# A change to a kernel

A Trainium2 kernel in Tile. Each change is traced through the code before it is run; then its result is given, and at the end why.

## The inputs

From the reference program:

~~~python
D_MODEL = 1024
BATCH = 1
SEQ = 2048
DEPTH = 1
DEC_BATCH = 8
DEC_SEQ = 8
PAST_LEN = 16384
PAGE_SIZE = 128
N_META = 16
D_CONV = D_MODEL
CONV_W = 31
D_POOL = D_MODEL
POOL_WINDOWS = (2, 4, 8, 16)
N_POOL_GROUPS = len(POOL_WINDOWS)
POOL_GC = D_POOL // N_POOL_GROUPS
POOL_MAX = max(POOL_WINDOWS)
D_FF = ((8 * D_MODEL // 3 + 127) // 128) * 128
FFN_CONV_W = 3
D_IN = 2 * D_CONV + D_POOL + 2 * D_MODEL
EPS = 1e-6
kernel_name = "hybrid_conformer_pool_convffn_decoder_step"
_first_inputs = setup_inputs
_narrow_inputs = setup_inputs
~~~

The reference program's inputs, by name, type and shape:

~~~text
x_prompt: float32 [1, 2048, 1024]
x_sample: float32 [8, 8, 1024]
state_conv: float32 [1, 8, 30, 1024]
state_pool: float32 [1, 8, 15, 1024]
state_ffn: float32 [1, 8, 2, 5632]
meta_tokens: float32 [16, 1024]
norm1_g: float32 [1, 1024]
w_in: float32 [1, 1024, 5120]
conv_dw: float32 [1, 31, 1024]
conv_b: float32 [1, 1024]
ln_g: float32 [1, 1024]
ln_b: float32 [1, 1024]
w_conv_out: float32 [1, 1024, 1024]
w_pool: float32 [1, 4, 256, 256]
pool_scale: float32 [1, 1024]
w_out: float32 [1, 1024, 1024]
norm2_g: float32 [1, 1024]
w_up: float32 [1, 1024, 5632]
ffn_dw: float32 [1, 3, 5632]
w_down: float32 [1, 2816, 1024]
final_g: float32 [1024]
~~~

## The kernel

This version passes the check below. Parts that the changes do not touch are left out, as marked.

~~~python
import sys
from contextlib import ExitStack
import concourse.bass as bass
import concourse.tile as tile
from concourse import mybir
from concourse._compat import with_exitstack
F32 = mybir.dt.float32
F32R = mybir.dt.float32r
I32 = mybir.dt.int32
AF = mybir.ActivationFunctionType
ALU = mybir.AluOpType
P = 128
D = 1024
KC = D // P
F = 2816
FC = F // P
CW = 31
HC = CW - 1
WINS = (2, 4, 8, 16)
HP = 15
NS = 8
TS = 8
NSAMP = NS * TS
N_META = 16
SEQ = 2048
# ... lines 26 to 37 stand in the diff
O_N1, O_N2, O_FG, O_CB, O_LG, O_LB, O_PS, O_DW = 0, 8, 16, 24, 32, 40, 48, 56
O_FD = O_DW + KC * CW
# ... lines 40 to 63 stand in the diff
        self.log = {}
        self.ring = {}
    @staticmethod
    def span(ap):
        return ap.offset, ap.offset + 1 + sum((n - 1) * s for s, n in ap.ap[1:])
    def over(self, ap):
        lo, hi = self.span(ap)
        return [v for (a, b), v in self.log.get(ap.tensor.name, {}).items() if a < hi and lo < b]
    def ready(self, ap, eng=None):
        return max((v[0][0] + (LATE if v[0][1] != eng else 0.0) for v in self.over(ap)), default=0.0)
    def put(self, eng, cost, outs, ins, late=0.0):
# ... lines 75 to 84 left out
    def alloc(self, tag, bufs, ap):
        ring = self.ring.setdefault(tag, [])
        if len(ring) >= bufs:
            old = self.log.get(ring[-bufs], {})
            end = max((max(v) for v in old.values()), default=(0.0, ""))
            self.log.setdefault(ap.tensor.name, {})[self.span(ap)] = [end, (0.0, "")]
        ring.append(ap.tensor.name)
        return ap
class Unit:
# ... lines 94 to 99 stand in the diff
@with_exitstack
def trunk(ctx: ExitStack, tc: tile.TileContext, A, O):
    nc = tc.nc
    cpool = ctx.enter_context(tc.tile_pool(name="cpool", bufs=1))
# ... lines 104 to 110 stand in the diff
        uid[0] += 1
        return f"{s}_{uid[0]}"
    def S(cols, dt=F32, what="s"):
        assert cols <= S_COLS
        t = spool.tile([P, cols], dt, tag="s", name=nm(what))
        held.append(t)
        return t
    held = []
    def room(k):
        def ok():
            held[:] = [t for t in held if sys.getrefcount(t) > 3]
            return len(held) + k <= S_SLOTS - RESERVE
# ... lines 123 to 129 stand in the diff
            n *= d
        return n
    def tt(out, a, b, op):
        nc.vector.tensor_tensor(out=out, in0=a, in1=b, op=op)
        pace.put("dve", size(out) / 0.96 + 68 + 60 * (b.space == bass.MemoryType.PSUM), [out], [a, b])
    def stt(out, a, s, b, op0, op1):
        nc.vector.scalar_tensor_tensor(out=out, in0=a, scalar=s, in1=b, op0=op0, op1=op1)
        fixed = (68 if isinstance(s, float) else 129) + SMALL * (size(out) < 128)
        pace.put("dve", size(out) / 0.96 + fixed, [out], [a, b])
    def ts(out, a, s1, s2, op0, op1=None):
        if op1 is None:
            nc.vector.tensor_scalar(out=out, in0=a, scalar1=s1, scalar2=None, op0=op0)
        else:
            nc.vector.tensor_scalar(out=out, in0=a, scalar1=s1, scalar2=s2, op0=op0, op1=op1)
        pace.put("dve", size(out) / 1.92 + 130, [out], [a])
    def act(out, a, func, **kw):
        nc.scalar.activation(out, a, func, **kw)
        ptr = sum(not isinstance(v, float) for v in kw.values())
        pace.put("act", size(out) / 1.2 + 93 + 93 * ptr + 51 * (a.space == bass.MemoryType.PSUM), [out], [a])
    def pcopy(out, a):
        nc.gpsimd.tensor_copy(out, a)
        pace.put("pool", 220.0, [out], [a])
    def load(out, src):
        nc.sync.dma_start(out=out, in_=src)
        pace.put("dma", size(out) * P * 4 / 340.0, [out], [], late=2000.0)
    def store(dst, src):
        nc.sync.dma_start(out=dst, in_=src)
        pace.put("dma", size(src) * P * 4 / 340.0, [], [src], late=2000.0)
    def mm(out, lhsT, rhs, start, stop, rate=1.0):
        nc.tensor.matmul(out, lhsT=lhsT, rhs=rhs, start=start, stop=stop)
        pace.put("pe", size(out) * rate / 2.4 + 2.5, [out], [lhsT, rhs])
    cst = cpool.tile([P, NCST], F32, tag="cst", name="cst")
    half = cpool.tile([P, O_FD - O_LG], F32, tag="half", name="half")
    ones = cpool.tile([P, P], F32, tag="ones", name="ones")
    ahist = cpool.tile([P, KC, HC], F32, tag="ahist", name="ahist")
    phist = cpool.tile([P, KC, HP], F32, tag="phist", name="phist")
    hhist = [cpool.tile([P, KC, 2], F32R, tag=f"hhist{i}", name=f"hhist{i}") for i in range(2)]
    uhist = cpool.tile([P, 2 * FC, 2], F32, tag="uhist", name="uhist")
    def col(o):
# ... lines 169 to 208 stand in the diff
            wsplits[j] = Task(("w", j), w_split(j))
            wstate["split"] += 1
    def w_ahead(i, first):
        w_start(first)
        split_upto(min(i + SURE, first + LEAD - 1))
    def split_upto(i):
        for j in sorted(wsplits):
            if j <= i:
# ... lines 217 to 259 stand in the diff
        ts(q, m, 0.375, 1.25, ALU.mult, ALU.add)
        tt(q, q, m, ALU.mult)
        stt(r, q, 1.875, r, ALU.add, ALU.mult)
# ... lines 263 to 281 stand in the diff
            q = None
            if c < KC:
                s = yield from src(c)
                yield from room(1)
                q = S(n)
                act(q, s, AF.Square)
                del s
            if prev is not None:
                yield at(prev)
                if acc is None:
                    acc = prev
# ... lines 293 to 296 left out
    def x_load(b, c, c0=0, c1=None):
        c1 = WIDTHS[b] if c1 is None else c1
        x = S(c1 - c0)
        load(x, A["x"][c, :, COL0[b] + c0 : COL0[b] + c1])
        return x
    def staggered(first):
        prev = None
        for c in range(KC + 1):
            cur = None
            if c < KC:
                cur = first(c)
                if not isinstance(cur, tuple):
                    cur = yield from cur
            if prev:
                x, hi, lo = prev
                yield at(hi)
                tt(lo, x, hi.bitcast(F32), ALU.subtract)
# ... lines 314 to 333 stand in the diff
        yield from room(3)
        xs = [x_load(b, c) for c in range(2)]
        def src(c):
            x = xs.pop(0)
            if c + 2 < KC:
# ... lines 339 to 342 left out
    def h_make(b, last):
        while ("rstd1", b) not in R:
            yield "cond", lambda: ("rstd1", b) in R
        W, r = WIDTHS[b], R["rstd1", b]
        xs = []
        h = []
        R["h", b] = h
        def first(c):
            while len(xs) + c < min(c + AHEAD, KC):
                yield from room(1)
                xs.append(x_load(b, len(xs) + c))
            x = xs.pop(0)
            yield at(x)
            stt(x, x, col(O_N1 + c), r, ALU.mult, ALU.mult)
            yield from room(2)
            hi, lo = S(W, F32R), S(W, F32R)
            act(hi, x, AF.Copy)
            h.append((hi, lo))
            return x, hi, lo
        yield from staggered(first)
        if last:
            del R["rstd1", b]
    def past(b, key, c, rows, src, bufs):
        if NPB[b] == WIDTHS[b]:
            return None
        def pre():
            t = mpool.tile([P, NS, rows + TS], F32, tag=key, name=nm(key), bufs=bufs)
# ... lines 370 to 405 stand in the diff
        o = mpool.tile([P, NS, TS], F32, tag="sc", name=nm("sc"), bufs=KC)
        k = CW - 1
        act(o, s[:, :, k : k + TS], AF.Identity, scale=col(O_DW + c * CW + k), bias=col(O_CB + c))
        odd = mpool.tile([P, NS, TS], F32, tag="sc2", name=nm("sc2"), bufs=1)
        ts(odd, s[:, :, 1 : 1 + TS], col(O_DW + c * CW + 1), None, ALU.mult)
        yield at(o)
        for k in [0, *range(2, CW - 1)]:
            acc = odd if k % 2 else o
            stt(acc, s[:, :, k : k + TS], col(O_DW + c * CW + k), acc, ALU.mult, ALU.add)
            if k % 2:
                yield
        tt(o, o, odd, ALU.add)
        R["sc", c] = o
    def conv_pair(b, c):
# ... lines 420 to 431 stand in the diff
            k = CW - 1
            act(cv[:, :n], a[:, k : k + n], AF.Identity, scale=hcol(O_DW + cc * CW + k), bias=col(O_CB + cc))
            if n != WIDTHS[b]:
                act(cv[:, n:].rearrange("p (a c) -> p a c", a=NS), R.pop(("sc", cc)), AF.Copy)
            yield at(cv)
# ... lines 437 to 440 left out
    def conv_norm(b):
        W = WIDTHS[b]
# ... lines 443 to 447 left out
        acc = None
        for c in range(KC):
            cv = yield from sums(c)
            if c == 1:
                yield from room(1)
                acc = S(W)
                tt(acc, R["cv", b, 0], cv, ALU.add)
            elif c:
                tt(acc, acc, cv, ALU.add)
        yield at(acc)
        ps = rsums(acc, W)
        del acc
# ... lines 460 to 466 stand in the diff
            cv = R["cv", b, c]
            tt(cv, cv, mu, ALU.subtract)
            yield
# ... lines 470 to 476 stand in the diff
    def silu(b):
        W = WIDTHS[b]
        R["s", b] = []
        stage = {}
        for c in range(KC + 2):
            if c < KC:
                ok = lambda: R.get(("cvn", b), 0) > c
# ... lines 484 to 486 left out
                cv = R.pop(("cv", b, c))
# ... lines 488 to 492 left out
            if 0 < c <= KC:
                cv, t = stage.pop(c - 1)
                yield at(cv)
                stt(t, t, 1.0, cv, ALU.add, ALU.mult)
                hi, lo = S(W, F32R), S(W, F32R)
# ... lines 498 to 500 left out
            if c > 1:
                t, hi, lo = stage.pop(c - 2)
                yield at(hi)
                tt(lo, t, hi.bitcast(F32), ALU.subtract)
                R["s", b].append((hi, lo))
# ... lines 506 to 524 stand in the diff
            cur, step, L = u, 1, u.shape[-1]
            while step < WINS[g]:
                if len(u.shape) == 2:
                    nxt = S(L)
                else:
                    nxt = mpool.tile(list(u.shape), F32, tag="pu2", name=nm("uw"), bufs=2)
                lo = 2 * step - 1
                tt(nxt[..., lo:L], cur[..., lo:L], cur[..., lo - step : L - step], ALU.add)
                cur, step = nxt, 2 * step
# ... lines 534 to 542 left out
        if b == 0:
            e = mpool.tile([P, 16], F32, tag="e", name=nm("e"), bufs=2)
            tt(e, cur[:, HP : HP + 16], cst[:, O_IC + 16 * g : O_IC + 16 * g + 16], ALU.mult)
            tt(pf[:, :16], e, u[:, HP : HP + 16], ALU.subtract)
        hi, lo = S(W, F32R), S(W, F32R)
        act(hi, pf, AF.Copy)
        yield at(hi)
        tt(lo, pf, hi.bitcast(F32), ALU.subtract)
# ... lines 551 to 574 stand in the diff
        yield at(hi)
        tt(lo, q, hi.bitcast(F32), ALU.subtract)
        R.setdefault(("m", b), []).append((hi, lo))
    def x_again(b):
# ... lines 579 to 677 stand in the diff
        o = S(KC * HC).rearrange("p (a c) -> p a c", a=KC)
        act(o, ahist, AF.Copy, scale=0.5)
        store(O["conv_p"], o)
        store(O["pool_p"], phist)
        del o
        ok = lambda: R.get("uhist") == 2 * FC
        while not ok():
            yield "cond", ok
        store(O["ffn_p"], uhist)
    units = []
# ... lines 688 to 695 stand in the diff
            u.joined = True
    def add_task(name, gen, start=0, after=()):
# ... lines 698 to 711 stand in the diff
            ps = box.pop()
# ... lines 713 to 768 stand in the diff
            box = []
            def mmf(w):
# ... lines 771 to 788 stand in the diff
            if k == 2:
                mark["mid", b] = len(units)
# ... lines 791 to 901 stand in the diff
            add_task(("cv", b + 1), conv_norm(b + 1), after=[("sc", c) for c in range(KC)] if b + 1 == SBLK else ())
    add_task(("hist",), histories(), mark["WO", NBLK - 1])
    now = {"i": 0}
    def step(t, force=False):
        if not force and t.cond is not None and t.cond[0] != "at" and not t.cond[1]():
            return False
        t.cond = None
        try:
            y = next(t.gen)
        except StopIteration:
            t.done = True
            return True
        t.cond = y
        if force and y is not None and y[0] == "cond" and not y[1]():
            raise RuntimeError(f"{t.name} can't be forced")
        return True
    posts = []
    def wait(t):
        return t.cond[1] if t.cond is not None and t.cond[0] == "at" else 0.0
    def under_way():
# ... lines 922 to 928 stand in the diff
    def force(name):
        t = tasks[name]
        for other in t.after:
            force(other)
        free = pace.free
        while not t.done:
            if wait(t) <= free["dve"]:
# ... lines 936 to 938 left out
            if any(wait(o) <= free["dve"] and step(o) for o in live):
                continue
            o = min([t] + [o for o in live if free["dve"] < wait(o)], key=wait)
            free["dve"] = wait(o)
# ... lines 943 to 948 left out
    def drip():
        free = pace.free
        while free["dve"] < free["pe"] - SLACK:
# ... lines 952 to 955 left out
            if any(wait(t) <= free["dve"] and step(t) for t in live):
                continue
            soon = [t for t in live if free["dve"] < wait(t) < free["pe"] - SLACK]
            if not soon:
                break
            t = min(soon, key=wait)
            free["dve"] = wait(t)
            step(t)
# ... lines 964 to 977 stand in the diff
        i = 0
        while i < len(units):
            now["i"] = i
            e = i + 1
            while e < len(units) and units[e].joined:
                e += 1
            group = units[i:e]
            needs = [name for u in group for name in u.needs]
            flush(0 if group[0].wait or any(not tasks[name].done for name in needs) else 1)
            if i == 0:
                force(needs[0])
                act(half, cst[:, O_LG:O_FD], AF.Copy, scale=0.5)
# ... lines 990 to 996 stand in the diff
                    drip()
            for u in group:
                posts.append(Task("post", u.post()))
            if e < len(units):
# ... lines 1001 to 1007 left out
_OUTS = {
# ... lines 1009 to 1016 left out
def kernel(**inputs):
# ... lines 1018 to 1020 left out
    I = {k: np.asarray(v) for k, v in inputs.items()}
    def cols(v):
        return v.reshape(-1, P).T
# ... lines 1024 to 1032 left out
    samp = I["x_sample"].reshape(NSAMP, D)
# ... lines 1034 to 1038 left out
    cst = np.concatenate(
        [
            cols(I["norm1_g"][0]), cols(I["norm2_g"][0]), cols(I["final_g"]), cols(I["conv_b"][0]),
            cols(I["ln_g"][0]), cols(I["ln_b"][0]), cols(I["pool_scale"][0]),
            I["conv_dw"][0].reshape(CW, KC, P).transpose(2, 1, 0).reshape(P, KC * CW),
            I["ffn_dw"][0].reshape(3, 2 * FC, P).transpose(2, 1, 0).reshape(P, 2 * FC * 3),
# ... lines 1045 to 1052 left out
        "w_in": wtiles(I["w_in"][0]),
        "w_co": wtiles(I["w_conv_out"][0]),
        "w_out": wtiles(I["w_out"][0]),
        "w_up": wtiles(I["w_up"][0]),
        "w_dn": wtiles(I["w_down"][0]),
# ... lines 1058 to 1064 left out
    A = {k: nc.dram_tensor(f"in_{k}", v.shape, mybir.dt.from_np(v.dtype), kind="ExternalInput").ap() for k, v in arrays.items()}
    O = {k: nc.dram_tensor(f"out_{k}", s, F32, kind="ExternalOutput").ap() for k, s in _OUTS.items()}
# ... lines 1067 to 1084 left out
~~~

## The check

Each version is built for the chip and then run in the instruction-level simulator with its race detector on. The run must end, and the outputs must be finite and agree with the reference within bounds. A version can fail by a data race, a semaphore race, a deadlock, NaN or inf, wrong values, a read of memory that it has not written, or a refusal by the build. The simulator fills memory that was never written with NaN and refuses most reads of bytes that still belong to an earlier tile. Tile gives a tile its slot at its first write; tiles of one tag take their slots in the order in which the code first writes them, while other ready work may be reordered; a deadlock over slots is found when the kernel is built.

## Change 1, to the kernel above

~~~diff
--- before.py
+++ after.py
@@ -26,12 +26,11 @@
 NP_ALL = N_META + SEQ
 EPS = 1e-6
 MAGIC = float(0x5F3759DF)
-NBLK = 3
-SBLK = 2
+NBLK = 5
+SBLK = NBLK - 1
 TOT = NP_ALL + NSAMP
-_W = TOT // NBLK // 4 * 4
-WIDTHS = [_W + 4 * (i >= NBLK - (TOT - NBLK * _W) // 4) for i in range(NBLK)]
-assert sum(WIDTHS) == TOT and all(w % 4 == 0 for w in WIDTHS)
+WIDTHS = [424, 426, 426, 426, 426]
+assert sum(WIDTHS) == TOT and all(w % 2 == 0 for w in WIDTHS)
 COL0 = [sum(WIDTHS[:i]) for i in range(NBLK)]
 NPB = [w - (NSAMP if i == SBLK else 0) for i, w in enumerate(WIDTHS)]
 WMAX = max(WIDTHS)
@@ -40,24 +39,21 @@
 O_IC = O_FD + 2 * FC * 3
 O_ID = O_IC + 4 * 16
 NCST = O_ID + P
-S_SLOTS = 52
+S_SLOTS = 76
 S_COLS = max(HC + WMAX, WMAX + 2)
-W_BUFS = 4
-RAW_BUFS = 2
+W_BUFS = 5
+RAW_BUFS = 3
+PS_BUFS = 8
 F_GROUPS = (6, 5, 5, 6)
-LEAD = 4
+LEAD = W_BUFS
 SURE = 2
 LATE = 130.0
 AHEAD = 4
-RESERVE = 3
+RESERVE = 4
 SLACK = 200.0
 SMALL = 16
 JOIN = 3
-LAST_GROUPS = (8, 7, 7)
-OWN = 4
 POOL_ORDER = (1, 0, 3, 2)
-BOTH, FIRST, SECOND = (0, 1), (0,), (1,)
-SPLIT = (FIRST, SECOND)
 class Pace:
     def __init__(self):
         self.free = dict(pe=0.0, dve=0.0, act=0.0, pool=0.0, dma=0.0)
@@ -94,6 +90,11 @@
     def __init__(self, w, mm, post, needs, wait):
         self.w, self.mm, self.post, self.needs, self.wait = w, mm, post, needs, wait
         self.joined = False
+class Weight:
+    def __init__(self, key, src):
+        self.key, self.src, self.n = key, src, src.shape[1]
+        self.raw = self.hi = self.lo = None
+        self.known = self.again = False
 class Task:
     def __init__(self, name, gen):
         self.name, self.gen, self.done, self.cond, self.start, self.after = name, gen, False, None, 0, ()
@@ -104,7 +105,8 @@
     spool = ctx.enter_context(tc.tile_pool(name="spool", bufs=S_SLOTS))
     wpool = ctx.enter_context(tc.tile_pool(name="wpool", bufs=W_BUFS))
     mpool = ctx.enter_context(tc.tile_pool(name="mpool", bufs=2))
-    ppool = ctx.enter_context(tc.tile_pool(name="ppool", bufs=4, space=bass.MemoryType.PSUM))
+    ppool = ctx.enter_context(tc.tile_pool(name="ppool", bufs=PS_BUFS, space=bass.MemoryType.PSUM))
+    dpool = ctx.enter_context(tc.tile_pool(name="dpool", bufs=1, space=bass.MemoryType.DRAM))
     pace = Pace()
     uid = [0]
     def nm(s):
@@ -123,7 +125,7 @@
         if not ok():
             yield "room", ok
     def PSUM():
-        return pace.alloc("ps", 4, ppool.tile([P, 2, 512], F32, tag="ps", name=nm("ps")))
+        return pace.alloc("ps", PS_BUFS, ppool.tile([P, 512], F32, tag="ps", name=nm("ps")))
     def size(ap):
         n = 1
         for d in ap.shape[1:]:
@@ -169,40 +171,47 @@
         return cst[:, o : o + 1]
     def hcol(o):
         return half[:, o - O_LG : o - O_LG + 1]
-    def hw(b):
-        return WIDTHS[b] // 2
-    def cols(b, ts_):
-        return ts_[0] * hw(b), (ts_[-1] + 1) * hw(b)
-    def sb(ap, b, ts_):
-        c0, c1 = cols(b, ts_)
-        return ap[:, c0:c1].rearrange("p (a c) -> p a c", a=len(ts_))
-    def ps_of(ps, b, ts_, off=0):
-        return ps[:, : len(ts_), off : off + hw(b)]
     R = {}
     wq = []
+    kept = {}
     wsplits = {}
-    wstate = {"load": 0, "split": 0, "done": 0}
+    wstate = {"load": 0, "split": 0, "done": 0, "first": 0}
     def w_loads():
-        while wstate["load"] < min(len(wq), wstate["done"] + RAW_BUFS):
-            src, n = wq[wstate["load"]][:2]
-            raw = pace.alloc("raw", RAW_BUFS, wpool.tile([P, n], F32, tag="raw", name=nm("raw"), bufs=RAW_BUFS))
-            load(raw, src)
-            wq[wstate["load"]].append(raw)
+        while True:
+            i = wstate["load"]
+            if i >= min(len(wq), wstate["done"] + RAW_BUFS, wstate["first"] + LEAD):
+                break
+            q = wq[i]
+            n = q.n
+            q.raw = pace.alloc("raw", RAW_BUFS, wpool.tile([P, n], F32, tag="raw", name=nm("raw"), bufs=RAW_BUFS))
+            load(q.raw, q.src)
+            q.lo = pace.alloc("wl", W_BUFS, wpool.tile([P, n], F32R, tag="wl", name=nm("wl")))
+            q.known = q.key in kept
+            if q.known:
+                load(q.lo.bitcast(F32), kept[q.key])
             wstate["load"] += 1
     def w_split(i):
-        while len(wq[i]) < 3:
-            yield "cond", lambda: len(wq[i]) > 2
-        n, raw = wq[i][1], wq[i][2]
-        wh = pace.alloc("wh", W_BUFS, wpool.tile([P, n], F32R, tag="wh", name=nm("wh")))
-        wl = pace.alloc("wl", W_BUFS, wpool.tile([P, n], F32R, tag="wl", name=nm("wl")))
-        wq[i].append((wh, wl))
-        yield "at", max(pace.ready(wh), pace.ready(raw))
-        act(wh, raw, AF.Copy)
-        yield at(wh)
-        tt(wl, raw, wh.bitcast(F32), ALU.subtract)
+        q = wq[i]
+        while q.raw is None:
+            yield "cond", lambda: q.raw is not None
+        q.hi = pace.alloc("wh", W_BUFS, wpool.tile([P, q.n], F32R, tag="wh", name=nm("wh")))
+        yield "at", max(pace.ready(q.hi), pace.ready(q.raw))
+        act(q.hi, q.raw, AF.Copy)
+        if not q.known:
+            yield at(q.hi)
+            tt(q.lo, q.raw, q.hi.bitcast(F32), ALU.subtract)
+            if q.again:
+                stores.append(q)
+        q.raw = None
         wstate["done"] += 1
         w_loads()
+        if len(stores) > 1 or (stores and q.known):
+            p = stores.pop(0)
+            kept[p.key] = dpool.tile([P, p.n], F32, tag=f"keep_{len(kept)}", name=f"keep_{len(kept)}")
+            store(kept[p.key], p.lo.bitcast(F32))
+    stores = []
     def w_start(first):
+        wstate["first"] = first
         w_loads()
         while wstate["split"] < min(len(wq), first + LEAD):
             j = wstate["split"]
@@ -217,43 +226,35 @@
                 t = wsplits.pop(j)
                 while not t.done:
                     step(t, True)
-    def gemm(ps, w, pairs, rng, woff=0):
+    def gemm(ps, w, pairs, c0, c1, woff=0):
         wh, wl = w
         last = len(pairs) - 1
         for k, (xh, xl) in enumerate(pairs):
             w0 = woff + k * P
-            for i, (c0, c1) in enumerate(rng):
-                o = ps[:, i, : c1 - c0]
-                mm(o, wl[:, w0 : w0 + P], xh[:, c0:c1], k == 0, False)
-                mm(o, wh[:, w0 : w0 + P], xl[:, c0:c1], False, False)
-                mm(o, wh[:, w0 : w0 + P], xh[:, c0:c1], False, k == last)
+            o = ps[:, : c1 - c0]
+            mm(o, wl[:, w0 : w0 + P], xh[:, c0:c1], k == 0, False)
+            mm(o, wh[:, w0 : w0 + P], xl[:, c0:c1], False, False)
+            mm(o, wh[:, w0 : w0 + P], xh[:, c0:c1], False, k == last)
             yield
-    def rng(b, ts_, halo=0):
-        h = hw(b)
-        return [(t * h, (t + 1) * h + halo) for t in ts_]
     def at(ap):
         return "at", pace.ready(ap)
     def rsums(acc, n):
-        ps = PSUM()
-        k = 1 if n <= 512 else 2
-        for t in range(k):
-            mm(ps[:, t, : n // k], ones, acc[:, t * (n // k) : (t + 1) * (n // k)], True, True, 4.0)
-        return ps[:, :k, : n // k]
+        ps = PSUM()[:, :n]
+        mm(ps, ones, acc[:, :n], True, True, 4.0)
+        return ps
     def rstd_ps(src, n):
         acc = yield from sumsq(src, n)
         yield at(acc)
-        halves = 1 if n <= 512 else 2
-        h = n // halves
-        cuts = [(t, c) for t in range(halves) for c in [*range(0, h - P + 1, P)] + [h - P] * (h % P > 0)]
+        cuts = [*range(0, n - P + 1, P)] + [n - P] * (n % P > 0)
         k = len(cuts)
         ps = PSUM()
-        for j, (t, c) in enumerate(cuts):
-            mm(ps[:, 0, j : j + 1], acc[:, t * h + c : t * h + c + P], ones[:, :1], True, True, 64.0)
+        for j, c in enumerate(cuts):
+            mm(ps[:, j : j + 1], acc[:, c : c + P], ones[:, :1], True, True, 64.0)
         del acc
         yield at(ps)
         w = mpool.tile([P, 4, 6], F32, tag="rs", name=nm("rs"), bufs=3)
         v, r, m, q = (w[:, i, :k] for i in range(4))
-        ts(v, ps[:, 0, :k], EPS, None, ALU.add)
+        ts(v, ps[:, :k], EPS, None, ALU.add)
         ts(r.bitcast(I32), v.bitcast(I32), -0.5, MAGIC, ALU.mult, ALU.add)
         tt(m, r, r, ALU.mult)
         stt(m, m, -1.0, v, ALU.mult, ALU.mult)
@@ -263,19 +264,17 @@
         tt(m, r, r, ALU.mult)
         stt(m, m, -0.5, v, ALU.mult, ALU.mult)
         stt(r, m, 1.5, r, ALU.add, ALU.mult)
-        for j, (t, c) in enumerate(cuts):
-            mm(ps[:, t, c : c + P], w[:, 1, j : j + 1].to_broadcast([P, P]), cst[:, O_ID : O_ID + P], True, True, 4.0)
+        for j, c in enumerate(cuts):
+            mm(ps[:, c : c + P], w[:, 1, j : j + 1].to_broadcast([P, P]), cst[:, O_ID : O_ID + P], True, True, 4.0)
         yield at(ps)
-        return ps[:, :halves, :h]
+        return ps[:, :n]
     def rstd_of(src, n):
         ps = yield from rstd_ps(src, n)
         yield from room(1)
         out = S(n)
-        act(wide(out, ps), ps, AF.Copy)
+        act(out, ps, AF.Copy)
         yield at(out)
         return out
-    def wide(x, ps):
-        return x.rearrange("p (a c) -> p a c", a=ps.shape[1])
     def sumsq(src, n):
         acc, prev = None, None
         for c in range(KC + 1):
@@ -314,20 +313,21 @@
                 del x, hi, lo
             prev = cur
             yield
-    def norm1_first(ts_):
-        c0, c1 = cols(0, ts_)
-        xs = [x_load(0, c, c0, c1) for c in range(KC)]
+    def norm1_first():
+        xs = [x_load(0, c) for c in range(KC)]
         yield at(xs[0])
         def src(c):
             yield
             return xs[c]
-        r = yield from rstd_of(src, c1 - c0)
-        if ts_[0] == 0:
-            R["h", 0] = [(S(WIDTHS[0], F32R), S(WIDTHS[0], F32R)) for _ in range(KC)]
+        r = yield from rstd_of(src, WIDTHS[0])
+        h = R["h", 0] = []
         def first(c):
-            stt(xs[c], xs[c], col(O_N1 + c), r, ALU.mult, ALU.mult)
-            act(R["h", 0][c][0][:, c0:c1], xs[c], AF.Copy)
-            return xs[c], *(x[:, c0:c1] for x in R["h", 0][c])
+            x = xs[c]
+            stt(x, x, col(O_N1 + c), r, ALU.mult, ALU.mult)
+            hi, lo = S(WIDTHS[0], F32R), S(WIDTHS[0], F32R)
+            act(hi, x, AF.Copy)
+            h.append((hi, lo))
+            return x, hi, lo
         yield from staggered(first)
     def norm1_rstd(b):
         W = WIDTHS[b]
@@ -370,36 +370,27 @@
             load(t, A[src][c])
             R[key, c] = t
         return pre
-    def gate_post(b, c, ts_, ps):
-        if ts_[0] == 0:
-            R["t", b, c] = S(WIDTHS[b])
-        act(sb(R["t", b, c], b, ts_), ps_of(ps, b, ts_), AF.Tanh, scale=0.5)
+    def gate_post(b, c, ps):
+        W = WIDTHS[b]
+        R["t", b, c] = S(W)
+        act(R["t", b, c], ps[:, :W], AF.Tanh, scale=0.5)
         yield
-    def value_post(b, c, ts_, ps):
-        n, h, t = NPB[b], hw(b), R["t", b, c]
-        if ts_[0] == 0:
-            a = S(HC + n)
-            pcopy(a[:, :HC], ahist[:, c, :])
-            R["a", b, c] = [a, None, 0]
-        a = R["a", b, c][0]
-        if n == WIDTHS[b]:
-            stt(sb(a[:, HC:], b, ts_), sb(t, b, ts_), 1.0, ps_of(ps, b, ts_), ALU.add, ALU.mult)
-        else:
+    def value_post(b, c, ps):
+        W, n, t = WIDTHS[b], NPB[b], R.pop(("t", b, c))
+        a = S(HC + n)
+        pcopy(a[:, :HC], ahist[:, c, :])
+        stt(a[:, HC:], t[:, :n], 1.0, ps[:, :n], ALU.add, ALU.mult)
+        if n != W:
             s = R["sa", c]
-            stt(a[:, HC : HC + h], t[:, :h], 1.0, ps[:, 0, :h], ALU.add, ALU.mult)
-            stt(a[:, HC + h : HC + n], t[:, h:n], 1.0, ps[:, 1, : n - h], ALU.add, ALU.mult)
             new = t[:, n:].rearrange("p (a c) -> p a c", a=NS)
-            stt(new, new, 1.0, ps[:, 1, n - h : h].rearrange("p (a c) -> p a c", a=NS), ALU.add, ALU.mult)
+            stt(new, new, 1.0, ps[:, n:W].rearrange("p (a c) -> p a c", a=NS), ALU.add, ALU.mult)
             ts(s[:, :, HC:], new, 0.5, None, ALU.mult)
             store(O["conv_s"][c], s)
-            R["a", b, c][1] = 1
-        if ts_[-1] == 1:
-            pcopy(ahist[:, c, :], a[:, n : n + HC])
-            R["a", b, c][2] = 1
-            del R["t", b, c]
+        pcopy(ahist[:, c, :], a[:, n : n + HC])
+        R["a", b, c] = a
         yield
     def sample_conv(c):
-        ok = lambda: R.get(("a", SBLK, c), (0, 0, 0))[1]
+        ok = lambda: ("a", SBLK, c) in R
         while not ok():
             yield "cond", ok
         s = R.pop(("sa", c))
@@ -420,12 +411,12 @@
         n = NPB[b]
         both = []
         for cc in (c, c + 1):
-            ok = lambda cc=cc: R.get(("a", b, cc), (0, 0, 0))[2] and (n == WIDTHS[b] or ("sc", cc) in R)
+            ok = lambda cc=cc: ("a", b, cc) in R and (n == WIDTHS[b] or ("sc", cc) in R)
             while not ok():
                 yield "cond", ok
         yield from room(2)
         for cc in (c, c + 1):
-            a = R.pop(("a", b, cc))[0]
+            a = R.pop(("a", b, cc))
             cv = S(WIDTHS[b])
             R["cv", b, cc] = cv
             both.append((cc, a, cv))
@@ -460,7 +451,7 @@
         yield at(ps)
         yield from room(1)
         mu = S(W)
-        act(mu.rearrange("p (a c) -> p a c", a=2), ps, AF.Copy)
+        act(mu, ps, AF.Copy)
         def src(c):
             if c == 0:
                 yield at(mu)
@@ -470,7 +461,7 @@
             return cv
         ps = yield from rstd_ps(src, W)
         for c in range(KC):
-            cv = wide(R["cv", b, c], ps)
+            cv = R["cv", b, c]
             tt(cv, cv, ps, ALU.mult)
             R["cvn", b] = c + 1
             yield
@@ -506,19 +497,16 @@
                 del t, hi, lo
             yield
     def pool_post(b, c, ps):
-        W, h, n = WIDTHS[b], hw(b), NPB[b]
+        W, n = WIDTHS[b], NPB[b]
         samp = n != W
         g = c // 2
         u = S(HP + n)
         pcopy(u[:, :HP], phist[:, c, :])
+        act(u[:, HP:], ps[:, :n], AF.Copy)
         if samp:
             us = R.pop(("su", c))
-            act(u[:, HP : HP + h], ps[:, 0, :h], AF.Copy)
-            act(u[:, HP + h : HP + n], ps[:, 1, : n - h], AF.Copy)
-            act(us[:, :, HP:], ps[:, 1, n - h : h].rearrange("p (a c) -> p a c", a=NS), AF.Copy)
+            act(us[:, :, HP:], ps[:, n:W].rearrange("p (a c) -> p a c", a=NS), AF.Copy)
             store(O["pool_s"][c], us)
-        else:
-            act(sb(u[:, HP:], b, BOTH), ps_of(ps, b, BOTH), AF.Copy)
         pcopy(phist[:, c, :], u[:, n : n + HP])
         yield at(u)
         def window(u):
@@ -551,24 +539,24 @@
         R["p", b, c] = (hi, lo)
     def wp_post(b, c, ps):
         q = S(WIDTHS[b])
-        act(sb(q, b, BOTH), ps_of(ps, b, BOTH), AF.Copy, scale=hcol(O_PS + c))
+        act(q, ps[:, : WIDTHS[b]], AF.Copy, scale=hcol(O_PS + c))
         R["pb", b, c] = q
         yield
     def gb_post(b, c, ps):
         t = S(WIDTHS[b])
-        act(sb(t, b, BOTH), ps_of(ps, b, BOTH), AF.Tanh, scale=0.5)
+        act(t, ps[:, : WIDTHS[b]], AF.Tanh, scale=0.5)
         yield at(t)
         q = R["pb", b, c]
         stt(q, t, 1.0, q, ALU.add, ALU.mult)
     def ga_post(b, c, ps):
         t = S(WIDTHS[b])
-        act(sb(t, b, BOTH), ps_of(ps, b, BOTH), AF.Tanh, scale=0.5)
+        act(t, ps[:, : WIDTHS[b]], AF.Tanh, scale=0.5)
         R["ta", b, c] = t
         yield
     def co_post(b, c, ps):
         W = WIDTHS[b]
         t, q = R.pop(("ta", b, c)), R.pop(("pb", b, c))
-        stt(sb(t, b, BOTH), sb(t, b, BOTH), 1.0, ps_of(ps, b, BOTH), ALU.add, ALU.mult)
+        stt(t, t, 1.0, ps[:, :W], ALU.add, ALU.mult)
         stt(q, t, 0.5, q, ALU.mult, ALU.add)
         hi, lo = S(W, F32R), S(W, F32R)
         act(hi, q, AF.Copy)
@@ -579,99 +567,81 @@
         for c in range(KC):
             R["x1", b, c] = x_load(b, c)
         yield
-    def add_post(b, c, ts_, ps, key):
+    def add_post(b, c, ps, key):
         x = R["x1", b, c]
-        tt(sb(x, b, ts_), sb(x, b, ts_), ps_of(ps, b, ts_), ALU.add)
+        tt(x, x, ps[:, : WIDTHS[b]], ALU.add)
         if key:
-            for t in ts_:
-                R[key, b, t] = c + 1
+            R[key, b] = c + 1
         yield
-    def x_part(b, ts_, key):
-        c0, c1 = cols(b, ts_)
+    def x_part(b, key):
         def src(c):
-            ok = lambda: all(R.get((key, b, t), 0) > c for t in ts_)
+            ok = lambda: R.get((key, b), 0) > c
             while not ok():
                 yield "cond", ok
-            x = R["x1", b, c][:, c0:c1]
+            x = R["x1", b, c]
             yield at(x)
             return x
         return src
-    def norm2(b, ts_):
+    def norm2(b):
         W, n = WIDTHS[b], NPB[b]
-        c0, c1 = cols(b, ts_)
-        r = yield from rstd_of(x_part(b, ts_, "x1n"), c1 - c0)
-        if ts_[0] == 0:
-            R["h2", b] = []
+        r = yield from rstd_of(x_part(b, "x1n"), W)
+        R["h2", b] = []
         def first(c):
             yield from room(3)
-            t = S(c1 - c0)
-            stt(t, R["x1", b, c][:, c0:c1], col(O_N2 + c), r, ALU.mult, ALU.mult)
-            if ts_[0] == 0:
-                pair = S(W + 2, F32R), S(W + 2, F32R)
-                for i in range(2):
-                    pcopy(pair[i][:, :2], hhist[i][:, c, :])
-                R["h2", b].append(pair)
-            hi, lo = (x[:, 2 + c0 : 2 + c1] for x in R["h2", b][c])
+            t = S(W)
+            stt(t, R["x1", b, c], col(O_N2 + c), r, ALU.mult, ALU.mult)
+            pair = S(W + 2, F32R), S(W + 2, F32R)
+            for i in range(2):
+                pcopy(pair[i][:, :2], hhist[i][:, c, :])
+            R["h2", b].append(pair)
+            hi, lo = (x[:, 2:] for x in pair)
             act(hi, t, AF.Copy)
             return t, hi, lo
         yield from staggered(first)
-        if ts_[-1] == 1 and b + 1 < NBLK:
+        if b + 1 < NBLK:
             for c in range(KC):
                 for i in range(2):
                     pcopy(hhist[i][:, c, :], R["h2", b][c][i][:, n : n + 2])
-    def up_conv(b, m, ts_, ps, t):
-        W, h, n = WIDTHS[b], hw(b), NPB[b]
+    def up_conv(b, m, ps, t):
+        W, n = WIDTHS[b], NPB[b]
         w = [col(O_FD + 3 * m + k) for k in range(3)]
-        o = sb(t, b, ts_)
-        act(o, ps_of(ps, b, ts_, 2), AF.Copy, scale=w[2])
-        samp = n != W and ts_[-1] == 1
+        act(t, ps[:, 2 : 2 + W], AF.Copy, scale=w[2])
+        samp = n != W
         if samp:
             us = R.pop(("sf", m))
-            new = ps[:, len(ts_) - 1, 2 + n - h : 2 + h].rearrange("p (a c) -> p a c", a=NS)
-            act(us[:, :, 2:], new, AF.Copy)
+            act(us[:, :, 2:], ps[:, 2 + n : 2 + W].rearrange("p (a c) -> p a c", a=NS), AF.Copy)
         yield at(t)
-        stt(o, ps_of(ps, b, ts_, 1), w[1], o, ALU.mult, ALU.add)
-        stt(o, ps_of(ps, b, ts_, 0), w[0], o, ALU.mult, ALU.add)
+        o = t[:, :n]
+        stt(o, ps[:, 1 : 1 + n], w[1], o, ALU.mult, ALU.add)
+        stt(o, ps[:, 0:n], w[0], o, ALU.mult, ALU.add)
         if samp:
             o = t[:, n:].rearrange("p (a c) -> p a c", a=NS)
-            ts(o, us[:, :, 2:], w[2], None, ALU.mult)
             stt(o, us[:, :, 1 : 1 + TS], w[1], o, ALU.mult, ALU.add)
             stt(o, us[:, :, 0:TS], w[0], o, ALU.mult, ALU.add)
             store(O["ffn_s"][m], us)
-        if b == NBLK - 1 and ts_[-1] == 1:
-            act(uhist[:, m, :], ps[:, len(ts_) - 1, n - h : 2 + n - h], AF.Copy)
+            act(uhist[:, m, :], ps[:, n : 2 + n], AF.Copy)
             R["uhist"] = R.get("uhist", 0) + 1
-    def v_post(b, f, ts_, ps):
-        if ts_[0] == 0:
-            R["v", b, f] = S(WIDTHS[b])
-        yield from up_conv(b, f, ts_, ps, R["v", b, f])
-    def g_post(b, f, ts_, ps):
-        if ts_[0] == 0:
-            R["g", b, f] = S(WIDTHS[b])
-            R["f", b, f] = S(WIDTHS[b], F32R), S(WIDTHS[b], F32R)
-        t, v = R["g", b, f], R["v", b, f]
-        yield from up_conv(b, FC + f, ts_, ps, t)
-        c0, c1 = cols(b, ts_)
-        t, v = t[:, c0:c1], v[:, c0:c1]
+    def v_post(b, f, ps):
+        R["v", b, f] = S(WIDTHS[b])
+        yield from up_conv(b, f, ps, R["v", b, f])
+    def g_post(b, f, ps):
+        W = WIDTHS[b]
+        t, v = S(W), R.pop(("v", b, f))
+        hi, lo = R["f", b, f] = S(W, F32R), S(W, F32R)
+        yield from up_conv(b, FC + f, ps, t)
         act(t, t, AF.Gelu_apprx_tanh)
         yield at(t)
         tt(v, v, t, ALU.mult)
-        hi, lo = (x[:, c0:c1] for x in R["f", b, f])
         act(hi, v, AF.Copy)
         yield at(hi)
         tt(lo, v, hi.bitcast(F32), ALU.subtract)
-        if ts_[-1] == 1:
-            del R["v", b, f], R["g", b, f]
-    def final(b, ts_):
-        c0, c1 = cols(b, ts_)
-        r = yield from (rstd_ps if b == NBLK - 1 and ts_[-1] == 1 else rstd_of)(x_part(b, ts_, "x2n"), c1 - c0)
+    def final(b):
+        r = yield from (rstd_ps if b == NBLK - 1 else rstd_of)(x_part(b, "x2n"), WIDTHS[b])
         for c in range(KC):
-            x = R["x1", b, c][:, c0:c1]
-            o = wide(x, r) if len(r.shape) == 3 else x
-            stt(o, o, col(O_FG + c), r, ALU.mult, ALU.mult)
-            store(O["y"][c, :, COL0[b] + c0 : COL0[b] + c1], x)
-            if ts_[-1] == 1:
-                del R["x1", b, c]
+            x = R.pop(("x1", b, c))
+            stt(x, x, col(O_FG + c), r, ALU.mult, ALU.mult)
+            store(O["y"][c, :, COL0[b] : COL0[b] + WIDTHS[b]], x)
+            del x
             yield
     def histories():
         yield from room(1)
@@ -688,8 +658,8 @@
     tasks = {}
     order = []
     mark = {}
-    def W(src):
-        wq.append([src, src.shape[1]])
+    def W(key, src):
+        wq.append(Weight(key, src))
         return len(wq) - 1
     def join(first):
         for u in units[first + 1 :]:
@@ -698,14 +668,14 @@
         tasks[name] = t = Task(name, gen)
         t.start, t.after = start, after
         order.append(t)
-    def std_unit(w, pairs, b, ts_, post, needs=(), wait=False, halo=0, pre=None, drop=None):
+    def std_unit(w, pairs, b, post, needs=(), wait=False, halo=0, pre=None, drop=None):
         box = []
         def mmf(w):
             if pre:
                 pre()
             ps = PSUM()
             box.append(ps)
-            yield from gemm(ps, w, pairs(), rng(b, ts_, halo))
+            yield from gemm(ps, w, pairs(), 0, WIDTHS[b] + halo)
             if drop:
                 del R[drop]
         def after():
@@ -713,56 +683,19 @@
             yield at(ps)
             yield from post(ps)
         units.append(Unit(w, mmf, after, needs, wait))
-    def gate(b, c, w, nd, ts_=BOTH):
-        std_unit(w, lambda: R["h", b], b, ts_, lambda ps: gate_post(b, c, ts_, ps), nd)
-    def value(b, c, w, nd, ts_=BOTH, drop=False):
-        std_unit(
-            w, lambda: R["h", b], b, ts_, lambda ps: value_post(b, c, ts_, ps), nd,
-            pre=past(b, "sa", c, HC, "st_conv", 3), drop=("h", b) if drop else None,
-        )
-    def w_gate(c):
-        return W(A["w_in"][KC + c])
-    def w_value(c):
-        return W(A["w_in"][c])
-    def G_first(own):
-        halves = [(("h1", 0, FIRST),), (("h1", 0, SECOND),)]
-        ws = [w_gate(0), w_value(0), w_gate(1)]
-        for ts_, nd in zip(SPLIT, halves):
-            i = len(units)
-            gate(0, 0, ws[0], nd, ts_)
-            value(0, 0, ws[1], nd, ts_)
-            join(i)
-            gate(0, 1, ws[2], nd, ts_)
-        n0, n1 = halves[1], (("h1", 1),)
-        value(0, 1, w_value(1), n0)
-        for c in range(2, KC):
-            both = c >= own
-            w = w_gate(c)
-            gate(0, c, w, n0)
-            if both:
-                gate(1, c, w, n1)
-            w = w_value(c)
-            value(0, c, w, n0)
-            if both:
-                value(1, c, w, n1)
-        for c in range(own):
-            gate(1, c, w_gate(c), n1)
-            value(1, c, w_value(c), n1, drop=c == own - 1)
-    def G(b, nd):
-        i = len(units)
-        gate(b, 0, w_gate(0), nd)
-        value(b, 0, w_value(0), nd)
-        gate(b, 1, w_gate(1), nd)
-        join(i)
-        value(b, 1, w_value(1), nd)
-        for c in range(2, KC):
-            gate(b, c, w_gate(c), nd)
-            value(b, c, w_value(c), nd, drop=c == KC - 1)
     def in_unit(b, part, c, post, nd, pre=None, drop=None):
         std_unit(
-            W(A["w_in"][part * KC + c]), lambda: R["h", b], b, BOTH, lambda ps: post(b, c, ps), nd, pre=pre, drop=drop
+            W(("in", part * KC + c), A["w_in"][part * KC + c]), lambda: R["h", b], b, lambda ps: post(b, c, ps), nd,
+            pre=pre, drop=("h", b) if drop else None,
         )
-    def PG(b, nd, ga):
+    def G(b, nd, drop):
+        i = len(units)
+        for c in range(KC):
+            in_unit(b, 1, c, gate_post, nd)
+            in_unit(b, 0, c, value_post, nd, past(b, "sa", c, HC, "st_conv", 3), drop and c == KC - 1)
+        for u in units[i + 1 : i + JOIN]:
+            u.joined = True
+    def PG(b, nd, joined):
         def zp(c):
             in_unit(b, 2, c, pool_post, nd, past(b, "su", c, HP, "st_pool", 3))
         def wp(g):
@@ -771,18 +704,18 @@
                 for d in range(2):
                     ps = PSUM()
                     box.append(ps)
-                    yield from gemm(ps, w, [R["p", b, 2 * g + k] for k in range(2)], rng(b, BOTH), d * 2 * P)
+                    yield from gemm(ps, w, [R["p", b, 2 * g + k] for k in range(2)], 0, WIDTHS[b], d * 2 * P)
                 for k in range(2):
                     del R["p", b, 2 * g + k]
             def post():
                 for d in range(2):
                     yield from wp_post(b, 2 * g + d, box.pop(0))
-            units.append(Unit(W(A["w_pool"][g]), mmf, post, nd, True))
-        i = len(units)
+            units.append(Unit(W(("pool", g), A["w_pool"][g]), mmf, post, nd, True))
+        mark["PG", b] = i = len(units)
         zs = [c for g in POOL_ORDER for c in (2 * g, 2 * g + 1)]
         for k in range(3):
             zp(zs[k])
-        if b:
+        if joined:
             join(i)
         zp(zs[3])
         for k, g in enumerate(POOL_ORDER):
@@ -791,111 +724,105 @@
             if 0 < k < 3:
                 zp(zs[2 * k + 2])
                 zp(zs[2 * k + 3])
-            elif k and ga:
+            elif k:
                 in_unit(b, 3, 0, ga_post, nd)
                 in_unit(b, 3, 1, ga_post, nd)
             wp(g)
             for c in (2 * g, 2 * g + 1):
                 in_unit(b, 4, c, gb_post, nd)
-        if ga:
-            for c in range(2, KC):
-                in_unit(b, 3, c, ga_post, nd, drop=("h", b) if c == KC - 1 else None)
-    def C(b, nd, ga):
+        for c in range(2, KC):
+            in_unit(b, 3, c, ga_post, nd, drop=c == KC - 1)
+    def C(b):
         mark["C", b] = len(units)
         for c in range(KC):
-            if ga:
-                in_unit(b, 3, c, ga_post, nd, drop=("h", b) if c == KC - 1 else None)
             std_unit(
-                W(A["w_co"][c]), lambda: R["s", b], b, BOTH, lambda ps, c=c: co_post(b, c, ps), (("s", b),),
+                W(("co", c), A["w_co"][c]), lambda: R["s", b], b, lambda ps, c=c: co_post(b, c, ps), (("s", b),),
                 drop=("s", b) if c == KC - 1 else None,
             )
-            if not ga and c == 2:
+            if c == 2:
                 join(mark["C", b])
-    def WO(b, parts):
+    def WO(b):
         mark["WO", b] = len(units)
-        for ts_ in parts:
-            for c in range(KC):
-                std_unit(
-                    W(A["w_out"][c]), lambda: R["m", b], b, ts_,
-                    lambda ps, c=c, ts_=ts_: add_post(b, c, ts_, ps, "x1n"), (("x", b),), wait=c == 0,
-                    drop=("m", b) if ts_ == parts[-1] and c == KC - 1 else None,
-                )
-    def up(b, m, w, nd, ts_=BOTH):
+        for c in range(KC):
+            std_unit(
+                W(("out", c), A["w_out"][c]), lambda: R["m", b], b, lambda ps, c=c: add_post(b, c, ps, "x1n"),
+                (("x", b),), wait=c == 0, drop=("m", b) if c == KC - 1 else None,
+            )
+    def up(b, m):
         f = m % FC
         std_unit(
-            w, lambda: R["h2", b], b, ts_, lambda ps: (g_post if m >= FC else v_post)(b, f, ts_, ps), nd, halo=2,
-            pre=past(b, "sf", m, 2, "st_ffn", 3) if ts_[-1] == 1 else None,
-            drop=("h2", b) if m == 2 * FC - 1 and ts_[-1] == 1 else None,
+            W(("up", m), A["w_up"][m]), lambda: R["h2", b], b, lambda ps: (g_post if m >= FC else v_post)(b, f, ps),
+            (("h2", b),), halo=2, pre=past(b, "sf", m, 2, "st_ffn", 3), drop=("h2", b) if m == 2 * FC - 1 else None,
         )
-    def w_up(m):
-        return W(A["w_up"][m])
-    def DN(b, f0, f1, parts=(BOTH,)):
+    def DN(b, f0, f1):
         first = len(units)
-        for ts_ in parts:
-            for c in range(KC):
-                def after(ps, c=c, ts_=ts_):
-                    yield from add_post(b, c, ts_, ps, "x2n" if f1 == FC else None)
-                    if c == KC - 1 and ts_[-1] == 1:
-                        for f in range(f0, f1):
-                            del R["f", b, f]
-                std_unit(
-                    W(A["w_dn"][c][:, f0 * P : f1 * P]), lambda: [R["f", b, f] for f in range(f0, f1)],
-                    b, ts_, after, (), c == 0,
-                )
-                if f1 == FC and c + 1 == JOIN and ts_ == parts[0]:
-                    join(first)
-    def FF(b, parts, last_parts):
-        mark["FF", b] = len(units)
-        ws = [w_up(0), w_up(FC), w_up(1)]
-        for ts_ in parts:
-            i = len(units)
-            for m, w in zip((0, FC, 1), ws):
-                up(b, m, w, (("h2", b, ts_),), ts_)
-            join(i)
-        nd = (("h2", b, parts[-1]),)
+        for c in range(KC):
+            def after(ps, c=c):
+                yield from add_post(b, c, ps, "x2n" if f1 == FC else None)
+                if c == KC - 1:
+                    for f in range(f0, f1):
+                        del R["f", b, f]
+            std_unit(
+                W(("dn", c, f0), A["w_dn"][c][:, f0 * P : f1 * P]), lambda: [R["f", b, f] for f in range(f0, f1)],
+                b, after, (), c == 0,
+            )
+            if f1 == FC and c + 1 == JOIN:
+                join(first)
+    def FF(b, late):
+        mark["FF", b] = i = len(units)
+        for m in (0, FC, 1):
+            up(b, m)
+        join(i)
         f0, pend = 0, None
-        groups = LAST_GROUPS if b == NBLK - 1 else F_GROUPS
-        for gs in groups:
+        for gs in F_GROUPS:
             for f in range(f0, f0 + gs):
                 if f > 1:
-                    up(b, f, w_up(f), nd)
+                    up(b, f)
                 if f:
-                    up(b, FC + f, w_up(FC + f), nd)
+                    up(b, FC + f)
                 if f == f0 and pend:
                     DN(b, *pend)
                     pend = None
             pend = (f0, f0 + gs)
             f0 += gs
         mark["up_end", b] = len(units)
-        DN(b, *pend, last_parts)
-    G_first(OWN)
-    PG(0, (("h1", 0, SECOND),), True)
-    parts = {0: SPLIT, NBLK - 1: SPLIT}
+        if late:
+            return pend
+        DN(b, *pend)
+    H1 = lambda b: (("h1", b),)
+    H1B = lambda b: (("h1b", b),)
+    G(0, H1(0), False)
+    PG(0, H1(0), False)
+    mark["G", 1] = len(units)
+    G(1, H1(1), False)
+    PG(1, H1(1), False)
     for b in range(NBLK):
-        if b:
-            PG(b, (("h1b", b),), False)
-        C(b, (("h1b", b),), b > 0)
-        WO(b, parts.get(b, (BOTH,)))
-        if 0 < b < NBLK - 1:
+        if b > 1:
+            PG(b, H1B(b), True)
+        C(b)
+        WO(b)
+        if b == NBLK - 1:
+            DN(b - 1, *late)
+        elif b:
             mark["G", b + 1] = len(units)
-            G(b + 1, (("h1", b + 1),))
-        FF(b, parts.get(b, (BOTH,)), SPLIT if b == NBLK - 1 else (BOTH,))
-    add_task(("h1", 0, FIRST), norm1_first(FIRST))
-    add_task(("h1", 0, SECOND), norm1_first(SECOND))
+            G(b + 1, H1(b + 1), True)
+        else:
+            mark["G", 2] = len(units)
+        late = FF(b, b == NBLK - 2)
+    add_task(("h1", 0), norm1_first())
     for b in range(NBLK):
         if b + 1 < NBLK:
             add_task(("r1", b + 1), norm1_rstd(b + 1), mark["WO", b] if b else 2)
-            add_task(("h1", b + 1), h_make(b + 1, False), mark["WO", b] if b else 0, [("r1", b + 1)])
+            add_task(("h1", b + 1), h_make(b + 1, b == 0), mark["WO", b] if b else 8, [("r1", b + 1)])
         if b == 0:
             add_task(("cv", 0), conv_norm(0))
-        add_task(("s", b), silu(b), mark["mid", b] if b else mark["C", 0] - 2, [("cv", b)])
+        add_task(("s", b), silu(b), mark["mid", b] if b > 1 else mark["C", b] - 8, [("cv", b)])
         add_task(("x", b), x_again(b), mark["WO", b])
-        for ts_ in parts.get(b, (BOTH,)):
-            add_task(("h2", b, ts_), norm2(b, ts_))
-        for ts_ in SPLIT if b == NBLK - 1 else (BOTH,):
-            add_task(("y", b, ts_), final(b, ts_))
+        add_task(("h2", b), norm2(b))
+        add_task(("y", b), final(b))
         if b + 1 < NBLK:
-            add_task(("h1b", b + 1), h_make(b + 1, True), mark["up_end", b], [("r1", b + 1)])
+            if b:
+                add_task(("h1b", b + 1), h_make(b + 1, True), mark["up_end", b], [("r1", b + 1)])
             if b + 1 == SBLK:
                 for c in range(KC):
                     add_task(("sc", c), sample_conv(c))
@@ -922,7 +849,7 @@
         posts[:] = [t for t in posts if not t.done]
         for j in [j for j in wsplits if wsplits[j].done]:
             del wsplits[j]
-        quiet = any(mark["WO", b] <= now["i"] < mark["FF", b] + 2 for b in parts)
+        quiet = any(mark["WO", b] <= now["i"] < mark["FF", b] + 2 for b in (0, NBLK - 1))
         ws = [wsplits[j] for j in sorted(wsplits)]
         rest = [t for t in order if not t.done and t.start <= now["i"]]
         return posts + ws + [t for t in rest if not (quiet and t.name[0] in ("cv", "sc"))]
@@ -964,14 +891,16 @@
     with tc.manual_schedule():
         nc.gpsimd.memset(ones, 1.0 / D)
         act(ahist[:, 0, :1], ones[:, :1], AF.Gelu_apprx_tanh)
-        step(tasks["h1", 0, FIRST], True)
+        step(tasks["h1", 0], True)
         w_start(0)
         load(cst, A["cst"])
-        step(tasks["h1", 0, SECOND], True)
         nc.gpsimd.memset(ahist, 0.0)
         nc.gpsimd.memset(phist, 0.0)
         for i in range(2):
             nc.gpsimd.memset(hhist[i].bitcast(F32), 0.0)
+        last = {q.key: i for i, q in enumerate(wq)}
+        for i, q in enumerate(wq):
+            q.again = last[q.key] > i
         oldest = [u.w for u in units]
         for i in reversed(range(len(units) - 1)):
             oldest[i] = min(oldest[i], oldest[i + 1])
@@ -990,7 +919,7 @@
             w_ahead(max(u.w for u in group), oldest[i])
             for name in needs:
                 force(name)
-            turns = [u.mm(wq[u.w][3]) for u in group]
+            turns = [u.mm((wq[u.w].hi, wq[u.w].lo)) for u in group]
             while turns:
                 turns = [t for t in turns if next(t, turns) is not turns]
                 if len(group) > 1:
~~~

### Trace

1. Hunks in order.
- Constants: `NBLK = 5`, `WIDTHS = [424, 426, 426, 426, 426]`, S_SLOTS 76, W_BUFS 5, RAW_BUFS 3, PS_BUFS 8, LEAD 5.
- `Weight` class; `ppool` gets 8 bufs of `[P, 512]`; new DRAM `dpool`.
- `w_loads`/`w_split`: tag "wl" allocated at load time; the low part is stored to `kept` and reloaded through `q.lo.bitcast(F32)`.
- `gemm`, `rsums`, `rstd_ps`, and all posts: one column range instead of two halves.
- `up_conv`: sample `ts` with `w[2]` removed; prompt taps limited to `:n`.
- Unit order: G0, PG0, G1, PG1, then the loop; the last DN of block 3 moves after WO(4).
- Task starts changed; `q.again` set.

2. Widths. 424 + 4·426 = 2128 = 16 + 2048 + 64. NPB[4] = 362. The widest matmul is 426 + 2 = 428 columns, inside one bank; 8 tiles fill 8 banks. In `rstd_ps`, n = 426 gives cuts 0, 128, 256, 298, so k = 4 ≤ 6, and 298 + 128 = 426. F32R moving widths go from multiples of 2 (354 and 356 with halo) to 424, 426, 428, still even.

3. SBUF per partition. S_COLS = 456, 1824 bytes = 57·32; 76 slots = 138624. The passing version had WMAX 712, 742·4 = 2968 padded to 2976, 52 slots = 154752. Weight tiles are at most 1024 columns, 4096 bytes: new raw 3 + wh 5 + wl 5 = 53248; old 2 + 4 + 4 = 40960. New 191872 against old 195712, so the total shrinks.

4. The unit list. The loop: b = 0 issues C, WO, FF(0). b = 1 issues C, WO, G(2), FF(1). b = 2 issues PG(2), C, WO, G(3), FF. b = 3 returns `late`; b = 4 issues PG(4), C, WO, DN(3, 16, 22), FF(4). `mark["mid", b]` exists for b > 1. `h_make(1, True)` deletes rstd1 after its one use; h1b is added for blocks 2, 3, 4 only. `R["h", 0]` and `R["h", 1]` are dropped at the end of their PG. History order: `ahist`, `phist` are updated in block order 0, 1, 2, 3, 4. `hhist` is updated at the end of `norm2(b)`, forced before FF(b), ahead of `norm2(b+1)`, which needs WO(b+1). Consistent.

5. `up_conv` values. `act(t, ps[:, 2 : 2 + W], scale=w[2])` writes all W columns; for the sample part this is w2 times `ps[:, 2+n : 2+W]`, equal to the removed `ts` on `us[:, :, 2:]`. The prompt taps no longer touch `t[:, n:]`. `uhist` takes `ps[:, n : n+2]`, the last two prompt columns with halo 2. Correct; `samp` holds only for block 4, so the count reaches 44.

6. Slot order of "wl". The tile is allocated at load, under `i < first + LEAD` = first + 5 with 5 bufs, so weight i−5 < `oldest`, and its units have already been issued. Known weights are first written at load (DMA), unknown ones at split. Can a known weight i+1 be written before unknown weight i? Yes, at G1 or similar boundaries (e.g. the last unknown ga weight of PG0 followed by known G1 weights). Live "wl" tiles always lie in [first, first+5), at most five, so a free slot exists whichever is written first. No deadlock from this.

7. Is `kept` read before it is written? `kept[p.key]` is set in the same Python statement pair as `store`; a later `load` of it is a tracked DRAM tile read after write, so Tile adds the wait. Reuse distance is at least 16 weights.

8. Does the delayed store hold `p.lo` too long? `stores` pops when it has two entries, or when a known split finishes. Entry p is stored at the end of the next again-split or known split. In FF(0) every key recurs: up keys and dn keys with the same F_GROUPS for all blocks. So p is stored at split p+1. Splits are stepped in sorted order but may interleave; p's slot is reused at load p+5, needing first ≥ p+1 and done ≥ p+3. done ≥ p+3 means at least three splits after p finished, one of which popped p if p had been appended. With first ≥ p+1 its unit has been issued, so p is done by then. The store precedes the reuse. A key that is unknown twice (not yet kept) does not arise. The last unknown, last DN of FF(0), is followed by known C(1), which pops it. End of PG0 followed by known G1 likewise.

9. Legality of the new DMA. `load(q.lo.bitcast(F32), kept[q.key])` is F32 to F32 on `nc.sync`. The Trainium skill, "DMA: Bandwidth & Descriptors", says a float32r destination always casts and casts are GpSimd-only; the bitcast removes the cast. The remaining question: the tile is then read by `mm` as F32R although its writer is an F32 DMA, while every other F32R operand is written by `act`/`tt` with F32R output. The one printed F32-view write, `memset(hhist[i].bitcast(F32), 0.0)`, feeds `pcopy`, not a matmul, so it is no precedent. A producer-must-round rule in the compiler would refuse this; the Trainium skill does not say whether one exists. The bytes themselves are already rounded values. This stays open.

10. S-slot pressure. At the start: `xs` 8 tiles held for all of `norm1_first`, h0 16, then h1 16 from unit 8, a/cv for blocks 0 and 1 (16), pb and ta for both blocks (32). After PG1: cv0, cv1 16, pb/ta 32, s0 growing to 16 as cv0 drains: about 64, peak during PG1 with h1 16 + ta0/pb0 16 + cv 16 + pb1 8 + ta1 8 + p pairs, near 70 to 76. Several `S` calls have no `room` guard, and a forced "room" does not raise. At b = 4: x1(3) 8, f pend 12, h 16, cv 8, pb/ta 16, s 16 partly: about 70. Tight, with 76 evidently sized for it; an overflow would be a build-time deadlock. The scheduling lines are partly left out.

11. PSUM slots. `rstd_ps` in `conv_norm` holds a tile across yields; joined groups take 3, posts lag by one group; 8 slots against the former 4 gives more room. `wp` post reads without `at`, which only paces.

12. Weighing. Indices, history order and the DRAM round trip close. The open items are the F32 DMA into a tile consumed by an F32R matmul (build refusal, if the rule exists) and slot pressure (deadlock). The explicit `bitcast(F32)` write is the only new producer type for a matmul operand, and no printed line rounds it to F32R; this is deterministic and met at build. It is forecast that the build refuses it, with a pass the close alternative.

Verdict before the run: the build refuses it (chance of passing: 42 in 100).

### Result

The version deadlocked.

~~~text
DeadlockException: Deadlock detected!
Tile sc2_3322_19698 (needed by I-19699, InstTensorScalarPtr from kernel.py::143) is waiting for a slot of tag 'sc2' of pool 'mpool' (bufs=1); all of that tag's slots are held by sc2_3320_19694.
If the tiles on a line above must be live at the same time, raise bufs= for their tag or give some of them another tag.
  line 996, in kernel: with tile.TileContext(nc) as tc:
~~~

## Trying a fix

Pool 'mpool' has one slot for tag 'sc2'. It is held by sc2_3320, and the write of sc2_3322, a `ts` on a new `odd` tile, waits for it. The names are two counts apart; the number between fits the next task's `o`. So `sample_conv` stopped at `yield at(o)` with `odd` written, and the next one wrote its own `odd` before the first had emitted its taps and `tt(o, o, odd, ALU.add)`. In the manual order the release comes after the waiter. Narrower units from `WIDTHS` and `NBLK` bring values of the last block sooner, likely while `norm2(3)` holds the vector engine, so two convolutions become ready together. Every concurrent task needs its own `odd`: at most KC. Two slots would not bound it. "st_conv" rests on the same pacing: its fourth load needs the first convolution finished; one slot is added.

~~~diff
--- before.py
+++ after.py
@@ -398,5 +398,5 @@
         k = CW - 1
         act(o, s[:, :, k : k + TS], AF.Identity, scale=col(O_DW + c * CW + k), bias=col(O_CB + c))
-        odd = mpool.tile([P, NS, TS], F32, tag="sc2", name=nm("sc2"), bufs=1)
+        odd = mpool.tile([P, NS, TS], F32, tag="sc2", name=nm("sc2"), bufs=KC)
         ts(odd, s[:, :, 1 : 1 + TS], col(O_DW + c * CW + 1), None, ALU.mult)
         yield at(o)
@@ -693,5 +693,5 @@
         for c in range(KC):
             in_unit(b, 1, c, gate_post, nd)
-            in_unit(b, 0, c, value_post, nd, past(b, "sa", c, HC, "st_conv", 3), drop and c == KC - 1)
+            in_unit(b, 0, c, value_post, nd, past(b, "sa", c, HC, "st_conv", 4), drop and c == KC - 1)
         for u in units[i + 1 : i + JOIN]:
             u.joined = True
~~~

Eight `sample_conv` tasks write eight `odd` tiles, so with KC slots none waits, whatever the interleaving. The cost is 7 · 256 = 1792 bytes, plus 1216 for the extra "st_conv" slot: 3008 bytes, below the 3840 that the change freed, so SBUF fits. What remains is hidden behind the deadlock: "st_conv" still depends on pacing, the 76 S slots are tight in block 4, and the F32 DMA into the F32R weight tiles is untested. These hold the forecast near even. Chance of passing: 60 in 100.

The patched version passed the check.

The pass confirms that private "sc2" slots remove the deadlock; the patched version was not run on a chip. The patch cures the fault for the check, adds no order and gives up 3008 bytes per partition. The need of the "st_conv" hunk is unproven. The S slots and the F32 DMA also held. Writing `odd` only after `yield at(o)` is another place to mend, though it would rest on task order.

## Why change 1 failed

The rule comes from the message and the code: under `tc.manual_schedule()`, when all slots of a tag are held, one must be released by instructions that the next tile's first write does not hold up; it does hold up the later ones on its own engine. The Trainium skill, "PSUM — Partial Sum Buffer", says the VectorE queue is strict FIFO. Before the change likely pacing alone protected these lines: by the `pace` costs a task's `stt` chain takes 6.1 µs, against 14.5 µs for a gate and value pair at width 712 and 8.6 µs at 426. Even 8.6 µs exceeds 6.1 µs, and the lines that build `live` in `drip` are left out, so what made two convolutions ready together is inferred; that they interleaved follows from the names and numbers in the message.

On a chip. The build stops while the instructions are being ordered, so no program exists and nothing reaches a chip.

The trace in hindsight. No step visited `sample_conv`, although the diff edits its condition and narrows the blocks. Steps 6, 10 and 11 counted slots for "wl", "s" and "ps" only. The eight `add_task(("sc", c), sample_conv(c))` stand without `after`, and step 4, which checked the history order, did not ask what orders those tasks among themselves.

Step 12 ranked first "the F32 DMA into a tile consumed by an F32R matmul", resting on a refusal rule that step 9 had left open. The patched version keeps `load(q.lo.bitcast(F32), kept[q.key])` and passes the check. The deadlock that step 12 left open, the slot pressure of step 10, concerned tag "s", and the patched version keeps `S_SLOTS = 76`; the close alternative it named was a pass.

Step 2's "354 and 356 with halo" is incomplete: the old halves were 354 and 356, with halo 356 and 358. Step 8's "at least three splits after p finished" is one too many: `done` ≥ p+3 taken in order covers splits 0 to p+2, so two follow p; its conclusion stands, since split p+1 already pops p. Step 9's "every other F32R operand is written by `act`/`tt`" is false: `pcopy(pair[i][:, :2], hhist[i][:, c, :])` writes the halo columns of the h2 operands on GpSimd.

To carry over. When a change alters block widths or unit order in a kernel that interleaves generator tasks, list every tag, unchanged ones included, whose tile stays live across a `yield`. Compare its `bufs` with the number of its tiles that can be live at once, over all tasks that can be stepped together. Under `tc.manual_schedule()`, fewer slots are enough only where one is released by instructions that the next tile's first write does not hold up; it does hold up the later ones on its own engine.
